# Residual rows copied to a scratch buffer in gather order for the expert phase, with the residual buffer lent to expert weights and refilled before the final add

A Trainium2 kernel in raw Bass, reviewed for correctness before it was run.

## The reference

~~~python
import jax
import jax.numpy as jnp
from jax import lax
import numpy as np
D_MODEL = 1024
BATCH = 1
SEQ = 256
DEPTH = 2
GRID_W = 64
HEAD_DIM = 64
RMS_EPS = 1e-6
NEG_INF = -1e30
Q_BLOCK = 128
A_HEADS = 4
NA_ROWS_MAX = 8
NA_COLS = 16
B_HEADS = 4
DILATED_BRANCHES = ((128, 1), (512, 4), (2048, 16))
C_HEADS = 8
C_KV_HEADS = 2
ROPE_THETA = 10000.0
A_W = A_HEADS * HEAD_DIM
B_W = B_HEADS * HEAD_DIM
C_W = C_HEADS * HEAD_DIM
C_KV_W = C_KV_HEADS * HEAD_DIM
MIX_W = A_W + B_W + C_W
IN_SPLITS = (A_W, A_W, A_W, B_W, B_W, B_W, C_W, C_KV_W, C_KV_W)
IN_COLS = sum(IN_SPLITS)
N_GROUPS = 4
EXPERTS_PER_GROUP = 8
N_EXPERTS = N_GROUPS * EXPERTS_PER_GROUP
TOP_K_IN_GROUP = 2
D_EXPERT = 512
MOE_BLOCK = 256
kernel_name = "hybrid_na_dilated_gqa_hiermoe_encoder"
def rms_norm(x, g):
    xf = x.astype(jnp.float32)
    y = xf * lax.rsqrt(jnp.mean(xf * xf, axis=-1, keepdims=True) + RMS_EPS)
    return (y * g.astype(jnp.float32)).astype(x.dtype)
def alibi_slopes(n):
    return jnp.exp2(-8.0 * jnp.arange(1, n + 1, dtype=jnp.float32) / n)
def axial_rope(x):
    b, s, h, d = x.shape
    n_freq = d // 4
    t = jnp.arange(s)
    inv_freq = ROPE_THETA ** (-jnp.arange(n_freq, dtype=jnp.float32) / n_freq)
    rows = (t // GRID_W).astype(jnp.float32)
    cols = (t % GRID_W).astype(jnp.float32)
    ang = jnp.stack([rows[:, None] * inv_freq, cols[:, None] * inv_freq], axis=1)
    cos = jnp.cos(ang)[None, :, None]
    sin = jnp.sin(ang)[None, :, None]
    xr = x.astype(jnp.float32).reshape(b, s, h, 2, 2, n_freq)
    x1, x2 = xr[..., 0, :], xr[..., 1, :]
    out = jnp.stack([x1 * cos - x2 * sin, x2 * cos + x1 * sin], axis=-2)
    return out.reshape(b, s, h, d).astype(x.dtype)
def neighbourhood_attention(q, k, v, rpb):
    bsz, s, h, hd = q.shape
    rows = s // GRID_W
    kh = min(NA_ROWS_MAX, rows)
    scale = hd ** -0.5
    qg = q.reshape(bsz, rows, GRID_W, h, hd)
    kg = k.reshape(bsz, rows, GRID_W, h, hd)
    vg = v.reshape(bsz, rows, GRID_W, h, hd)
    cols = jnp.arange(GRID_W)
    col_start = jnp.clip(cols - NA_COLS // 2, 0, GRID_W - NA_COLS)
    col_idx = col_start[:, None] + jnp.arange(NA_COLS)[None, :]
    dc = col_idx - cols[:, None]
    def row_block(args):
        r, q_row = args
        r0 = jnp.clip(r - kh // 2, 0, rows - kh)
        k_rows = lax.dynamic_slice_in_dim(kg, r0, kh, axis=1)
        v_rows = lax.dynamic_slice_in_dim(vg, r0, kh, axis=1)
        k_nb = k_rows[:, :, col_idx]
        v_nb = v_rows[:, :, col_idx]
        sc = jnp.einsum('bqhd,bkqjhd->bhqkj', q_row, k_nb,
                        preferred_element_type=jnp.float32) * scale
        dr = r0 + jnp.arange(kh) - r
        bias = rpb[:, (dr + NA_ROWS_MAX - 1)[None, :, None], (dc + NA_COLS - 1)[:, None, :]]
        sc = sc + bias.astype(jnp.float32)[None]
        p = jax.nn.softmax(sc.reshape(bsz, h, GRID_W, kh * NA_COLS), axis=-1)
        p = p.reshape(bsz, h, GRID_W, kh, NA_COLS).astype(v.dtype)
        return jnp.einsum('bhqkj,bkqjhd->bqhd', p, v_nb)
    out = lax.map(row_block, (jnp.arange(rows), qg.transpose(1, 0, 2, 3, 4)))
    return out.transpose(1, 0, 2, 3, 4).reshape(bsz, s, h * hd)
def dilated_attention(q, k, v):
    bsz, s, h, hd = q.shape
    scale = hd ** -0.5
    slopes = alibi_slopes(h)
    n_blocks = s // Q_BLOCK
    qb = q.reshape(bsz, n_blocks, Q_BLOCK, h, hd).transpose(1, 0, 2, 3, 4)
    def block(args):
        i, q_blk = args
        pos = i * Q_BLOCK + jnp.arange(Q_BLOCK)
        maxes, dens, nums = [], [], []
        for window, dil in DILATED_BRANCHES:
            half = window // (2 * dil)
            offs = dil * jnp.arange(-half, half + 1)
            kp = pos[:, None] + offs[None, :]
            valid = (kp >= 0) & (kp < s)
            kpc = jnp.clip(kp, 0, s - 1)
            k_sel = jnp.take(k, kpc, axis=1)
            v_sel = jnp.take(v, kpc, axis=1)
            sc = jnp.einsum('bqhd,bqjhd->bhqj', q_blk, k_sel,
                            preferred_element_type=jnp.float32) * scale
            sc = sc - slopes[:, None, None] * jnp.abs(offs).astype(jnp.float32)[None, None, :]
            sc = jnp.where(valid[None, None], sc, NEG_INF)
            m = jnp.max(sc, axis=-1)
            p = jnp.exp(sc - m[..., None])
            maxes.append(m)
            dens.append(jnp.sum(p, axis=-1))
            nums.append(jnp.einsum('bhqj,bqjhd->bhqd', p, v_sel.astype(jnp.float32)))
        m_all = jnp.max(jnp.stack(maxes), axis=0)
        wts = [jnp.exp(m - m_all) for m in maxes]
        num = sum(w[..., None] * n for w, n in zip(wts, nums))
        den = sum(w * d for w, d in zip(wts, dens))
        o = num / den[..., None]
        return o.transpose(0, 2, 1, 3).astype(q.dtype)
    out = lax.map(block, (jnp.arange(n_blocks), qb))
    return out.transpose(1, 0, 2, 3, 4).reshape(bsz, s, h * hd)
def gqa_attention(q, k, v):
    bsz, s, hq, hd = q.shape
    hkv = k.shape[2]
    grp = hq // hkv
    scale = hd ** -0.5
    n_blocks = s // Q_BLOCK
    qb = q.reshape(bsz, n_blocks, Q_BLOCK, hkv, grp, hd).transpose(1, 0, 2, 3, 4, 5)
    def block(q_blk):
        sc = jnp.einsum('bqkgd,bskd->bkgqs', q_blk, k,
                        preferred_element_type=jnp.float32) * scale
        p = jax.nn.softmax(sc, axis=-1).astype(v.dtype)
        return jnp.einsum('bkgqs,bskd->bqkgd', p, v)
    out = lax.map(block, qb)
    return out.transpose(1, 0, 2, 3, 4, 5).reshape(bsz, s, hq * hd)
def mixer_sublayer(x, norm_g, w_in, qk_g, rpb, mix_g, w_out):
    bsz, s, _ = x.shape
    h = rms_norm(x, norm_g)
    proj = h @ w_in
    qa, ka, va, qb, kb, vb, qc, kc, vc = jnp.split(proj, list(np.cumsum(IN_SPLITS)[:-1]), axis=-1)
    def heads(t):
        return t.reshape(bsz, s, t.shape[-1] // HEAD_DIM, HEAD_DIM)
    qa = rms_norm(heads(qa), qk_g[0, 0])
    ka = rms_norm(heads(ka), qk_g[0, 1])
    qb = rms_norm(heads(qb), qk_g[1, 0])
    kb = rms_norm(heads(kb), qk_g[1, 1])
    qc = axial_rope(rms_norm(heads(qc), qk_g[2, 0]))
    kc = axial_rope(rms_norm(heads(kc), qk_g[2, 1]))
    oa = neighbourhood_attention(qa, ka, heads(va), rpb)
    ob = dilated_attention(qb, kb, heads(vb))
    oc = gqa_attention(qc, kc, heads(vc))
    merged = jnp.concatenate([
        rms_norm(oa, mix_g[:A_W]),
        rms_norm(ob, mix_g[A_W:A_W + B_W]),
        rms_norm(oc, mix_g[A_W + B_W:]),
    ], axis=-1)
    return merged @ w_out
def hier_moe(h, w_rg, b_rg, w_re, b_re, w_gate, w_up, w_down):
    bsz, s, d = h.shape
    n = bsz * s
    xt = h.reshape(n, d)
    g_logits = jnp.dot(xt, w_rg, preferred_element_type=jnp.float32) + b_rg.astype(jnp.float32)
    g_prob = jax.nn.softmax(g_logits, axis=-1)
    grp = jnp.argmax(g_logits, axis=-1)
    p_grp = jnp.take_along_axis(g_prob, grp[:, None], axis=1)[:, 0]
    e_logits = (jnp.dot(xt, w_re, preferred_element_type=jnp.float32)
                + b_re.astype(jnp.float32)).reshape(n, N_GROUPS, EXPERTS_PER_GROUP)
    e_in = jnp.take_along_axis(e_logits, grp[:, None, None], axis=1)[:, 0]
    top_v, top_i = lax.top_k(e_in, TOP_K_IN_GROUP)
    gate = p_grp[:, None] * jax.nn.softmax(top_v, axis=-1)
    eid = (grp[:, None] * EXPERTS_PER_GROUP + top_i).reshape(-1).astype(jnp.int32)
    tok = jnp.repeat(jnp.arange(n, dtype=jnp.int32), TOP_K_IN_GROUP)
    wgt = gate.reshape(-1).astype(h.dtype)
    n_pairs = n * TOP_K_IN_GROUP
    cap = n_pairs + N_EXPERTS * MOE_BLOCK
    n_blk = cap // MOE_BLOCK
    order = jnp.argsort(eid)
    e_sorted = eid[order]
    counts = jnp.bincount(eid, length=N_EXPERTS)
    starts = jnp.cumsum(counts) - counts
    padded = (counts + MOE_BLOCK - 1) // MOE_BLOCK * MOE_BLOCK
    p_ends = jnp.cumsum(padded)
    p_starts = p_ends - padded
    dest = p_starts[e_sorted] + jnp.arange(n_pairs, dtype=jnp.int32) - starts[e_sorted]
    slot_tok = jnp.zeros((cap,), jnp.int32).at[dest].set(tok[order])
    slot_w = jnp.zeros((cap,), h.dtype).at[dest].set(wgt[order])
    blk_e = jnp.minimum(
        jnp.searchsorted(p_ends, jnp.arange(n_blk, dtype=jnp.int32) * MOE_BLOCK, side='right'),
        N_EXPERTS - 1)
    def expert_block(args):
        e, idx = args
        xb = xt[idx]
        return (jax.nn.silu(xb @ w_gate[e]) * (xb @ w_up[e])) @ w_down[e]
    y = lax.map(expert_block, (blk_e, slot_tok.reshape(n_blk, MOE_BLOCK))).reshape(cap, d)
    out = jnp.zeros_like(xt).at[slot_tok].add(y * slot_w[:, None])
    return out.reshape(bsz, s, d)
def setup_inputs(seed: int = 0) -> dict:
    key = jax.random.key(seed)
    ks = jax.random.split(key, 16)
    f32 = jnp.float32
    nrm = jax.random.normal
    return {
        "x": nrm(ks[0], (BATCH, SEQ, D_MODEL), f32),
        "norm1_g": 1.0 + 0.05 * nrm(ks[1], (DEPTH, D_MODEL), f32),
        "w_in": nrm(ks[2], (DEPTH, D_MODEL, IN_COLS), f32) * D_MODEL ** -0.5,
        "qk_norm_g": 1.0 + 0.05 * nrm(ks[3], (DEPTH, 3, 2, HEAD_DIM), f32),
        "na_rpb": 0.1 * nrm(ks[4], (DEPTH, A_HEADS, 2 * NA_ROWS_MAX - 1, 2 * NA_COLS - 1), f32),
        "mix_norm_g": 1.0 + 0.05 * nrm(ks[5], (DEPTH, MIX_W), f32),
        "w_out": nrm(ks[6], (DEPTH, MIX_W, D_MODEL), f32) * MIX_W ** -0.5,
        "norm2_g": 1.0 + 0.05 * nrm(ks[7], (DEPTH, D_MODEL), f32),
        "w_router_group": nrm(ks[8], (DEPTH, D_MODEL, N_GROUPS), f32) * D_MODEL ** -0.5,
        "b_router_group": 0.01 * nrm(ks[9], (DEPTH, N_GROUPS), f32),
        "w_router_expert": nrm(ks[10], (DEPTH, D_MODEL, N_EXPERTS), f32) * D_MODEL ** -0.5,
        "b_router_expert": 0.01 * nrm(ks[11], (DEPTH, N_EXPERTS), f32),
        "w_gate": nrm(ks[12], (DEPTH, N_EXPERTS, D_MODEL, D_EXPERT), f32) * D_MODEL ** -0.5,
        "w_up": nrm(ks[13], (DEPTH, N_EXPERTS, D_MODEL, D_EXPERT), f32) * D_MODEL ** -0.5,
        "w_down": nrm(ks[14], (DEPTH, N_EXPERTS, D_EXPERT, D_MODEL), f32) * D_EXPERT ** -0.5,
    }
def reference(x, norm1_g, w_in, qk_norm_g, na_rpb, mix_norm_g, w_out, norm2_g,
              w_router_group, b_router_group, w_router_expert, b_router_expert,
              w_gate, w_up, w_down):
    for l in range(DEPTH):
        x = x + mixer_sublayer(x, norm1_g[l], w_in[l], qk_norm_g[l], na_rpb[l],
                               mix_norm_g[l], w_out[l])
        x = x + hier_moe(rms_norm(x, norm2_g[l]), w_router_group[l], b_router_group[l],
                         w_router_expert[l], b_router_expert[l],
                         w_gate[l], w_up[l], w_down[l])
    return x
_drawn_inputs = setup_inputs
def setup_inputs(seed=0):
    import zlib
    import numpy as np
    out = dict(_drawn_inputs(seed))
    spreads = {}
    factors = {'b_router_group': 5.938, 'b_router_expert': 3.823}
    for name, (base, spread) in spreads.items():
        noise = np.random.default_rng([zlib.crc32(name.encode()), seed]).standard_normal(out[name].shape)
        drawn = base * np.exp(spread * noise) if base else spread * noise
        out[name] = jnp.asarray(drawn.astype(out[name].dtype))
    for name, factor in factors.items():
        out[name] = (out[name] * factor).astype(out[name].dtype)
    return out
~~~

## The kernel before

This version passed the check below.

Parts that the change does not touch are left out, as marked.

~~~python
from contextlib import ExitStack
import numpy as np
import concourse.bass as bass
from concourse import mybir
F32 = mybir.dt.float32
BF16 = mybir.dt.bfloat16
I32 = mybir.dt.int32
ALU = mybir.AluOpType
ACT = mybir.ActivationFunctionType
AX_X = mybir.AxisListType.X
P = 128
LAYERS = 2
SEQ, D = 256, 1024
TT = SEQ // P
KD = D // P
HD = 64
IN_COLS = 2304
EPS = 1e-6
BIG = 1e30
GRID = 64
SCALE = HD ** -0.5
GROUPS = ("C", "A", "B")
SEG0 = {"A": 0, "B": 768, "C": 1536}
SEG_COLS = 768
PARTS = {"C": ((512, 768), (0, 512)), "A": ((256, 768), (0, 256)), "B": ((256, 768), (0, 256))}
HEADS = {"C": (0, 8, 8, 2), "A": (10, 4, 14, 4), "B": (18, 4, 22, 4)}
NHEAD = 26
QUADS = [("C", 0, 0), ("C", 4, 0), ("C", 0, 1), ("C", 4, 1), ("A", 0, 0), ("A", 0, 1), ("B", 0, 0), ("B", 0, 1)]
NQ = len(QUADS)
CHUNKS = {"C": (0, 4, 4), "A": (4, 0, 2), "B": (6, 2, 2)}
OUTS = [(g, t, half) for g in GROUPS for t in range(2) for half in range(2)]
SUMS = [(g, t) for g in GROUPS for t in range(2)]
ROOTS = ("x0", "x1", "kC", "qC0", "qC1", "kA", "qA", "oC0", "kB", "qB", "oC1", "oA0", "oA1", "oB0", "oB1", "y0", "y1")
LENGTHS = ("kC", "qC0", "qC1", "kA", "qA", "kB", "qB")
TURNED = ("kC", "qC0", "qC1", "kA", "qA", "kB", "qB")
NG, NE, EPG = 4, 32, 8
DE = 512
KE = DE // P
PIECE = 2048
PIECES = 16
BESIDE = 7
AGAIN = 16
STATIC = (28, 29, 30, 31)
KINDS = [2, 2, 1, 1, 2] + [4] * 6
NS = len(STATIC)
NI = len(KINDS)
RANK0 = [sum(KINDS[:i]) for i in range(NI)]
TIME = [0, 1, 5, 2, 6, 3, 7, 4, 8, 9, 10]
PLACE = [P // n for n in KINDS]
ROUNDS = ("gate0", "gate1", "up0", "up1", "down0", "down1")
OUT_PIECES = (2, 3, 0, 1)
BESIDE_FREE = [("p_pv", 8, 24)] * 4 + [("p_logit", 2, 40), ("a_ms", 4, 41), ("p_pv", 8, 24)]
WHOLE_FROM = 3
TABLES, BIASES, TURNED_ROWS, EARLY = PIECES + 2, PIECES + 3, PIECES + 4, PIECES + 6
BESIDE_LAST = 7
HALVED = {(l, *key): 2 * l + n for l in range(LAYERS) for key, n in (((1, 5, 1), 1), ((2, 0, 0), 2), ((2, 0, 1), 2))}
def whole(i, r):
    return i >= WHOLE_FROM and (i < NI - 1 or r < 2)
def ring_plan():
    n_pieces = PIECES + BESIDE
    used, freed, when, plan = [0] * n_pieces, [None] * n_pieces, [0] * n_pieces, {}
    def take(key, n, done, time, allowed):
        starts = [i for i in allowed if i + n <= PIECES or n == 1 or n == 2 and i in (PIECES, TABLES)]
        pos = min(starts, key=lambda i: (max(when[i:i + n]), i))
        waits = {}
        for name, value in filter(None, freed[pos:pos + n]):
            waits[name] = max(value, waits.get(name, 0))
        if key in HALVED:
            used[pos] += 1
        for i in range(pos, pos + n):
            used[i] += i < pos + (2 if n == 3 else 1)
            freed[i], when[i] = done, time
        plan[key] = (pos, [used[i] for i in range(pos, pos + n)], sorted(waits.items()))
    ring, everything = range(PIECES), range(EARLY)
    for l in range(LAYERS):
        t0 = 1000 * l
        for g in range(3):
            take((l, "in", g), 3, ("p_proj", 12 * l + 4 * g + 4), t0 + 4 * g + 4, ring)
        for n, j in enumerate(OUT_PIECES):
            take((l, "out", j), 1, ("p_out", 12 * l + (4, 4, 8, 12)[n]), t0 + (16, 16, 26, 30)[n], ring)
        for n, (name, count, time) in enumerate(BESIDE_FREE):
            freed[PIECES + n], when[PIECES + n] = (name, (l + 1) * count), t0 + time
        for i, it in enumerate(TIME):
            q = l * NI + i
            for r, name in enumerate(ROUNDS):
                done = ("p_down", 2 * q + 2) if r == 5 else ("p_round", 5 * q + r + 1)
                for e in range(KINDS[it]):
                    allowed = [EARLY] if i == r == e == 0 else everything if i <= BESIDE_LAST else ring
                    if not whole(i, r):
                        take((l, i, r, e), 1, done, t0 + 100 + 10 * i + r, allowed)
# ... lines 91 to 94 left out
        for n in range(BESIDE):
            plan[l, "beside", PIECES + n] = freed[PIECES + n]
    return plan
PLAN = ring_plan()
PROJ = TT * IN_COLS
PROBT = TT * 512
KEYS = 6 * SEQ
QUERIES = 6 * SEQ
WORK = PROJ + PROBT + KEYS + QUERIES
def encoder(nc, a, out):
    ctx = ExitStack()
    with ctx:
        def sb(name, shape, dt=F32):
            return ctx.enter_context(nc.sbuf_tensor(name, shape, dt))
        def sem(name):
            return ctx.enter_context(nc.semaphore(name))
        ring = sb("ring", [P, PIECES * PIECE])
        x = sb("x", [P, TT, D])
        h = sb("h", [P, TT * D])
        hT = sb("hT", [P, KD, SEQ])
        work = sb("work", [P, WORK])
        kept = sb("kept", [P, 2 * PIECE])
        tables, biased = kept[:, 0:PIECE], kept[:, PIECE:2 * PIECE]
        gains = sb("gains", [P, 3 * KD])
        gain2 = sb("gain2", [P, LAYERS, KD])
# ... lines 120 to 143 left out
        code = sb("code", [P, NE + NS])
        item_off = sb("item_off", [P, NI])
        order = sb("order", [1, NE], I32)
        firsts = sb("firsts", [P, 2, TT, 8])
        spare = sb("spare", [P, 1])
        again = sb("again", [1, AGAIN + 1], I32)
        again_start = sb("again_start", [P, AGAIN])
        dil = tables[:, 0:4 * 3 * P].rearrange("p (h s) -> p h s", h=4)
        rope = tables[:, 4 * 3 * P:PIECE].rearrange("p (t n d) -> p t n d", t=TT, n=4)
        rel = biased[:, 0:4 * 6 * GRID].rearrange("p (h r c) -> p h r c", h=4, r=6)
        qkg = biased[:, 4 * 6 * GRID:4 * 6 * GRID + 6 * HD].rearrange("p (n d) -> p n d", n=6)
        both = biased[:, 4 * 6 * GRID + 6 * HD:PIECE].rearrange("p (n d) -> p n d", n=2)
        proj = work[:, 0:PROJ].rearrange("p (t c) -> p t c", t=TT)
        probT = work[:, PROJ:PROJ + PROBT].rearrange("p (k s) -> p k s", k=TT)
        keys = work[:, PROJ + PROBT:PROJ + PROBT + KEYS].rearrange("p (j s) -> p j s", j=6)
        queries = work[:, PROJ + PROBT + KEYS:WORK].rearrange("p (j s) -> p j s", j=6)
        hT_flat = hT[:].rearrange("p k s -> p (k s)")
        queries_b = hT_flat[:, 0:2 * SEQ].rearrange("p (j s) -> p j s", j=2)
        mixed = h[:].rearrange("p (c s) -> p c s", c=KD)
        qk_b = h[:, D:2 * D].rearrange("p (t c) -> p t c", t=TT)
        x_kc = x[:].rearrange("p t (c k) -> p t k c", k=KD)
        prob = [proj[:, :, c:c + 512].rearrange("p b (m s) -> p b m s", m=2) for c in (SEG0["C"], SEG0["B"])]
        turned_q = probT
        turned_k = keys[:, 2].rearrange("p (t c) -> p t c", t=TT)
        twice_k = keys[:, 4:6]
        k_c, q_a = proj[:, :, SEG0["C"] + 512:SEG0["C"] + 640], proj[:, :, 0:256]
        slots = [keys[:, 4], keys[:, 5], None, q_a[:, 0], q_a[:, 1], None, keys[:, 2], keys[:, 3]]
        def square_chunks(n):
            return k_c if slots[n] is None else slots[n].rearrange("p (c s) -> p c s", c=2)
        lengths = {"kC": h[:, 0:256].rearrange("p (t c) -> p t c", t=TT),
                   "qC0": h[:, 512:1024], "qC1": h[:, 0:512],
                   "kA": h[:, 1024:1536].rearrange("p (t c) -> p t c", t=TT),
                   "qA": h[:, 1536:2048].rearrange("p (t c) -> p t c", t=TT),
                   "kB": proj[:, :, 256:512], "qB": proj[:, :, 256:512]}
        staged = [queries.rearrange("p j s -> p (j s)"), hT_flat]
        flip = [s[0:GRID, 0:P] for s in staged]
        head_step = [250, 250]
        windows = [s[0:GRID, P:P + 3 * n + 250] for s, n in zip(staged, head_step)]
        gain_rows = [s[0:3 * KD, P + 3 * n + 250:2 * P + 3 * n + 250] for s, n in zip(staged, head_step)]
        beside = [work[:, 0:PIECE], work[:, PIECE:2 * PIECE], tables, biased, hT_flat, h[:], work[:, 2 * PIECE:3 * PIECE]]
        o = [2 * PIECE]
        def carve(n):
            o[0] += n
            return work[:, o[0] - n:o[0]]
        y = carve(D)
        hid = y[:, 0:DE]
        hidT = y[:, DE:2 * DE].rearrange("p (c s) -> p c s", c=KE)
        hot = carve(2 * TT * P).rearrange("p (n s) -> p n s", n=2 * TT)
        pickT = carve(TT * P).rearrange("p (t s) -> p t s", t=TT)
        pickw = carve(TT * P).rearrange("p (t s) -> p t s", t=TT)
        assert o[0] == 3 * PIECE
        pick = carve(TT * P).rearrange("p (t s) -> p t s", t=TT)
        xg = carve(KD * P).rearrange("p (k s) -> p k s", k=KD)
        lg, ra, rb = (carve(TT * 36).rearrange("p (t n) -> p t n", t=TT) for _ in range(3))
        oh = carve(2 * TT * NE).rearrange("p (c t n) -> p c t n", c=2, t=TT)
        oh1, oh2 = oh[:, 0], oh[:, 1]
        ohw = carve(2 * TT * NE).rearrange("p (c t n) -> p c t n", c=2, t=TT)
        chosen = carve(TT * NE // 2).bitcast(BF16).rearrange("p (t n) -> p t n", t=TT)
        beats = hot.rearrange("p n s -> p (n s)").rearrange("p (e f) -> p e f", f=NE)
        key, rank, base, cap, tmp1, tmp2, counts = (carve(NE) for _ in range(7))
# ... lines 204 to 208 left out
        over_key, over_rest, over_top = carve(NE + NS), carve(NE + NS), carve(AGAIN)
        over_int = carve(4 * AGAIN).bitcast(I32).rearrange("p (n j) -> p n j", n=4)
        over_yes = carve(AGAIN)
        over_n = carve(1)
        assert o[0] <= WORK
        bank = [ctx.enter_context(nc.psum_tensor(f"bank{i}", [P, 512], F32)) for i in range(8)]
        d_x = [sem(f"d_x{t}") for t in range(TT)]
        d_ident, d_gains, d_rel, d_mask, d_rope, d_qkg, d_route, d_gain2, d_const, d_out = (
            sem("d_" + n) for n in ("ident", "gains", "rel", "mask", "rope", "qkg", "route", "gain2", "const", "out"))
        d_lower = [sem("d_lower0"), sem("d_lower1")]
        d_last, d_dil, p_half = [sem("d_last0"), sem("d_last1")], sem("d_dil"), sem("p_half")
        landed = [sem(f"landed{i}") for i in range(PIECES + BESIDE)]
        p_gains, p_xT, p_proj, p_flip, p_turn, p_s, p_pt, p_pv, p_sum, p_out, p_yT, p_logit, p_rank = (
            sem("p_" + n) for n in ("gains", "xT", "proj", "flip", "turn", "s", "pt", "pv", "sum", "out", "yT", "logit", "rank"))
        p_gather, p_round, p_pickT, p_hidT, p_down, p_back = (
            sem("p_" + n) for n in ("gather", "round", "pickT", "hidT", "down", "back"))
        frees = {"p_proj": p_proj, "p_out": p_out, "p_round": p_round, "p_down": p_down, "p_pv": p_pv, "p_logit": p_logit}
        g_fold = sem("g_fold")
        a_ms, a_sq, a_turn, a_exp, a_pt, a_mixed, a_yT = (
            sem("a_" + n) for n in ("ms", "sq", "turn", "exp", "pt", "mixed", "yT"))
        frees["a_ms"] = a_ms
        a_rexp, a_silu, a_pickT, a_xg, a_hidT, a_y = (
            sem("a_" + n) for n in ("rexp", "silu", "pickT", "xg", "hidT", "y"))
        v_gains, v_xT, v_proj, v_rel, v_len, v_key, v_query, v_soft, v_norm, v_pt, v_sum, v_x, v_yT = (
            sem("v_" + n) for n in ("gains", "xT", "proj", "rel", "len", "key", "query", "soft", "norm", "pt", "sum", "x", "yT"))
        v_router, v_chosen, v_flags, v_order, v_step = (
            sem("v_" + n) for n in ("router", "chosen", "flags", "order", "step"))
        v_pick, v_pickw, v_xg, v_hid, v_y, v_istep = (sem("v_" + n) for n in ("pick", "pickw", "xg", "hid", "y", "istep"))
        v_back = [sem(f"v_back{n}") for n in range(4)]
        g_init, g_rstd, g_step, g_rope, g_route = (sem("g_" + n) for n in ("init", "rstd", "step", "rope", "route"))
        d_again = sem("d_again")
        r_pick, r_gather, r_xg, r_gate, r_up, r_silu, r_hid, r_hidT, r_hidT_out, r_pickT, r_pickT_out, r_down, r_y, r_back = (
            sem("r_" + n) for n in ("pick", "gather", "xg", "gate", "up", "silu", "hid", "hidT", "hidT_out", "pickT", "pickT_out",
                                    "down", "y", "back"))
        r_step, r_done = sem("r_step"), sem("r_done")
        seen = [sem(f"seen{i}") for i in range(5)]
        def group_in(l, g):
            pos = PLAN[l, "in", g][0]
            return ring[:, pos * PIECE:(pos + 3) * PIECE].rearrange("p (k c) -> p k c", k=KD)
        def rows(pos, k):
            piece = ring[:, pos * PIECE:(pos + 1) * PIECE] if pos < PIECES else beside[pos - PIECES]
            return piece.rearrange("p (k c) -> p k c", k=k)
        def rooted(l, name):
            return len(ROOTS) * l + ROOTS.index(name) + 1
        def need(eng, s, value):
            if value > 0:
                eng.wait_ge(s, value)
        def run_layers(eng, extra, mixers, first, item, rerun, seen_sem):
            eng.reg_mov(extra, 0)
# ... lines 258 to 272 left out
        apart = nc.dram_tensor("apart", (GRID, 4 * 250), F32, kind="Internal").ap()
        d_apart = sem("d_apart")
        block = ctx.enter_context(nc.Block())
        BACK = [(0, 0), (1, 0), (0, 1), (1, 1)]
# ... lines 277 to 299 left out
        def _(sp):
# ... lines 301 to 304 left out
            def kept_no_more(l, pos):
                name, value = PLAN[l, "beside", pos]
                sp.wait_ge(frees[name], value)
            def dil_load(l):
                if l:
                    kept_no_more(l - 1, TABLES)
                sp.dma_start(dil, a["c_dil"]).then_inc(d_dil, 16)
            def staged_loads(l):
                kept_no_more(l - 1, TURNED_ROWS)
                gain_loads(l)
                bias_loads(l)
# ... lines 316 to 330 left out
            def head_loads(l):
                if l:
                    kept_no_more(l - 1, TABLES)
                    kept_no_more(l - 1, BIASES)
                for half in range(2):
                    sp.dma_start(rope[:, :, 2 * half:2 * half + 2], a["c_rope"]).then_inc(d_rope, 16)
# ... lines 337 to 347 left out
            def piece_in(l, i, r, e, expert):
                pos, _, waits = PLAN[l, i, r, e]
                for name, value in waits:
                    sp.wait_ge(frees[name], value)
                w, k = weight(("w_gate", "w_up", "w_down")[r // 2], l, expert)
                half = r % 2
                sp.dma_start(rows(pos, k), w[:, 0, half * k:half * k + k]).then_inc(landed[pos], 16)
            def half_in(l, i, r, e, expert, half):
                pos, _, waits = PLAN[l, i, r, e]
                assert [name for name, _ in waits] == ["p_round"]
                if half == 0:
                    sp.wait_ge(p_half, HALVED[l, i, r, e])
                else:
                    for name, value in waits:
                        sp.wait_ge(frees[name], value)
                w, k = weight(("w_gate", "w_up", "w_down")[r // 2], l, expert)
                ks = slice(half * k // 2, (half + 1) * k // 2)
                sp.dma_start(rows(pos, k)[:, ks], w[:, 0, r % 2 * k + ks.start:r % 2 * k + ks.stop]).then_inc(landed[pos], 16)
            def whole_in(l, i, r, e, expert):
                pos, _, waits = PLAN[l, i, r, e]
                for name, value in waits:
                    sp.wait_ge(frees[name], value)
                w, k = weight(("w_gate", "w_up", "w_down")[r // 2], l, expert)
                two = (ring[:, pos * PIECE:(pos + 2) * PIECE] if pos < PIECES else work[:, 0:2 * PIECE] if pos == PIECES
                       else kept[:])
                sp.dma_start(two.rearrange("p (k c) -> p k c", k=2 * k), w[:, 0]).then_inc(landed[pos], 16)
            def lower_half_in(l, i, e, expert, part):
                pos, _, waits = PLAN[l, i, 5, e]
                if part == 0:
                    for name, value in waits:
                        sp.wait_ge(frees[name], value)
                w, k = weight("w_down", l, expert)
                ks, cols, done = [(slice(0, 2), slice(0, 512), landed[pos]), (slice(0, 1), slice(512, 1024), d_last[0])][part]
                sp.dma_start(rows(pos, k)[:, ks, cols], w[:, 0, k + ks.start:k + ks.stop, cols]).then_inc(done, 16)
            def mixers(l):
# ... lines 383 to 386 left out
                for g in range(3):
# ... lines 388 to 401 left out
                    lo = SEG0[GROUPS[g]]
                    pos, _, waits = PLAN[l, "in", g]
                    for name, value in waits:
                        sp.wait_ge(frees[name], value)
                    if g == 0:
                        for n, (c0, c1) in enumerate(PARTS["C"]):
# ... lines 408 to 418 left out
                for j in OUT_PIECES:
                    pos, _, waits = PLAN[l, "out", j]
                    for name, value in waits:
                        sp.wait_ge(frees[name], value)
                    src = a["w_out"][l:l + 1].rearrange("l (k p) c -> (l p) k c", k=KD)
                    sp.dma_start(rows(pos, 2), src[:, 2 * j:2 * j + 2]).then_inc(landed[pos], 16)
# ... lines 425 to 431 left out
            def item(l, i, q):
# ... lines 433 to 441 left out
                for r in range(6):
                    for e in range(n):
                        if i == r == e == 0:
                            continue
                        if early and PLAN[l, i, r, e][0] >= PIECES:
                            piece_in(l, 0, 0, 0, bass.ds(STATIC[0], 1))
                            early = False
# ... lines 449 to 480 left out
        def _(g):
# ... lines 482 to 490 left out
            def root(dst, src, least):
# ... lines 492 to 494 left out
                tt(dst, src, spread_to(mhalf, src), ALU.pow).then_inc(g_rstd, 1)
            def row_root(l, which, c, value):
                g.wait_ge(a_ms, value)
                root(rstd[:, c:c + 1], ms[:, c:c + 1], eps)
            def head_root(l, name, t=None):
# ... lines 500 to 555 left out
        def _(pe):
# ... lines 557 to 575 left out
            def project(l, i):
                name, t, (c0, c1) = unit(i)
                gi = i // 4
                pos, count, _ = PLAN[l, "in", gi]
                if i >= 2:
                    pe.wait_ge(v_proj, 12 * l + i - 1)
# ... lines 582 to 663 left out
            def values(l, n):
# ... lines 665 to 669 left out
                if g == "C":
                    for kt in range(TT):
                        for b in range(2):
                            last = matmul(bank[4][64 * b:64 * b + 64, 0:2 * P].rearrange("p (m s) -> p m s", m=2),
                                          quad_values(n, kt, 0), probT[:, kt].rearrange("p (m b s) -> p m b s", m=2, b=2)[:, :, b],
                                          start=(kt == 0), stop=(kt == 1))
                    last.then_inc(p_pv, 1)
                    return
                for m in range(2):
                    for kt in range(TT):
                        for b in range(2):
                            head = 2 * m + b
                            last = matmul(bank[4][64 * b:64 * b + 64, m * P:m * P + P], quad_values(n, kt, head),
                                          probT[:, kt, head * P:head * P + P], start=(kt == 0), stop=(kt == 1))
                last.then_inc(p_pv, 1)
            def squares(l, n):
                g, t = SUMS[n]
# ... lines 687 to 697 left out
            def out_product(l, n):
# ... lines 699 to 707 left out
                for c in range(count):
                    pos, landings, _ = PLAN[l, "out", (chunk0 + c) // 2]
                    if t == half == 0 and c % 2 == 0:
                        pe.wait_ge(landed[pos], 16 * landings[0])
# ... lines 712 to 720 left out
            def logits(l, t):
                pe.wait_ge(v_yT, 2 * l + t + 1)
                pe.wait_ge(a_yT, 2 * l + t + 1)
                for k in range(KD):
                    last = matmul(bank[4 + 2 * t][:, 0:36], hT[:, k, t * P:t * P + P],
                                  w_route[:, k, :], start=(k == 0), stop=(k == KD - 1))
                last.then_inc(p_logit, 1)
            def mixers(l):
                if l == 0:
# ... lines 730 to 816 left out
            def gathers(done, banks, lo=0, hi=KD):
                for k in range(lo, hi):
                    for t in range(TT):
                        last = nc.tensor.matmul(bank[banks[k // 4]][:, k % 4 * P:k % 4 * P + P], x_kc[:, t, k, :], pick[:, t, :],
                                                start=(t == 0), stop=(t == TT - 1))
                    if k % 4 == 3:
                        last.then_inc(done, 1)
            def gather_low(i, q):
                pe.wait_ge(v_pick, q + 1)
                if i >= 2:
                    pe.wait_ge(a_y, q - 1)
                gathers(p_gather, pair(i), 0, KD // 2)
            def gather_high(i, q):
                if i >= 2:
                    pe.wait_ge(v_y, q - 1)
                if i:
                    pe.wait_ge(a_pickT, q)
                gathers(p_gather, pair(i), KD // 2, KD)
            def gather(i, q):
                gather_low(i, q)
                gather_high(i, q)
            def first(l):
                gather(0, l * NI)
            hidc = hid.rearrange("p (f c) -> p c f", c=KE)
            def item(l, i, q):
                n_e, w = KINDS[TIME[i]], PLACE[TIME[i]]
                b0, b1 = pair(i)
                other = pair(i + 1)
                def round_of(r, banks, lhs, done):
                    k_count = KE if r >= 4 else KD
                    for e in range(n_e):
                        pos, count, _ = PLAN[l, i, r, e]
                        if count:
                            pe.wait_ge(landed[pos], 16 * count[0])
                    for n, b in enumerate(banks):
                        for kk in range(k_count // 2):
                            k = r % 2 * k_count // 2 + kk
                            for e in range(n_e):
                                pos = PLAN[l, i, r, e][0]
                                last = nc.tensor.matmul(bank[b][e * w:e * w + w, :], lhs[:, k, e * w:e * w + w],
                                                        rows(pos, k_count // 2)[:, kk, n * 512:n * 512 + 512],
                                                        start=(k == 0), stop=(k == k_count - 1))
                            if i == 0 and r < 2 and kk == 1:
# ... lines 860 to 862 left out
                def lower_rows(half, ks):
                    for kk in ks:
                        for e in range(n_e):
                            pos, count, _ = PLAN[l, i, 5, e]
                            if half == kk == 0:
                                for f in range(n_e if e == 0 else 0):
                                    pe.wait_ge(landed[PLAN[l, i, 5, f][0]], 16 * PLAN[l, i, 5, f][1][0])
                            if half and e == 0:
                                pe.wait_ge(d_last[kk], 16 * n_e * (l + 1))
# ... lines 872 to 970 left out
        def _(act):
            extra = act.alloc_register("act_extra")
            activation, copy = nc.scalar.activation, nc.scalar.copy
            def turned(l, name):
                return len(TURNED) * l + TURNED.index(name) + 1
            def mean_squares(t, c):
                activation(h[:, t * D:t * D + D], x[:, t, :], ACT.Square, scale=D ** -0.5, accum_out=ms[:, c:c + 1]).then_inc(a_ms, 1)
            def x_squares(l, t):
                if l == 0:
# ... lines 980 to 1000 left out
            def keys_turned(l, gi):
                name = "k" + GROUPS[gi]
                act.wait_ge(p_turn, turned(l, name))
                copy(keys[:, 2 * gi:2 * gi + 2, :].rearrange("p k s -> p (k s)"), bank[5][:, :]).then_inc(a_turn, 1)
            def queries_c_turned(l, t):
                act.wait_ge(p_turn, turned(l, ("qC0", "qC1")[t]))
                copy(queries[:, 0:4, t * P:t * P + P], bank[4 + t][:, :].rearrange("p (k s) -> p k s", k=4)).then_inc(a_turn, 1)
            def queries_turned(l, gi):
                act.wait_ge(p_turn, turned(l, ("qA", "qB")[gi - 1]))
                dst = queries[:, 4:6, :] if gi == 1 else queries_b
                copy(dst.rearrange("p k s -> p (k s)"), bank[5][:, :]).then_inc(a_turn, 1)
            def exponentials(l, n):
                g, _, t = QUADS[n]
# ... lines 1014 to 1025 left out
            def softmax_copied(l, n):
                act.wait_ge(p_pt, 2 * NQ * l + 2 * n + 1)
                if n:
                    act.wait_ge(p_pv, NQ * l + n)
                copy(probT[:, 0, :], bank[2 * (n % 2)][:, :]).then_inc(a_pt, 1)
            def heads_mixed(l, n):
                g, _, t = QUADS[n]
                chunk = quad_chunk(n)
                act.wait_ge(p_pv, NQ * l + n + 1)
                if n == 5:
                    act.wait_ge(p_sum, 6 * l + 2)
                for m in range(2):
                    gain = KD + (chunk + m + 4) % KD
                    nc.scalar.mul(mixed[:, chunk + m, t * P:t * P + P], bank[4][:, m * P:m * P + P], gains[:, gain:gain + 1])
                activation(square_chunks(n), bank[4][:, 0:256].rearrange("p (c s) -> p c s", c=2), ACT.Square,
                           scale=(CHUNKS[g][2] * P) ** -0.5).then_inc(a_mixed, 1)
            def routed_rows(l, t):
                act.wait_ge(v_x, 12 * l + 10 + 2 * t)
                mean_squares(t, 2 + t)
                act.wait_ge(p_yT, 4 * l + 2 * t + 2)
                copy(hT[:, 4:8, t * P:t * P + P], bank[2 * t + 1][:, :].rearrange("p (k s) -> p k s", k=4)).then_inc(a_yT, 1)
            def mixers(l):
                if l == 0:
                    act.wait_ge(g_init, 4)
                x_squares(l, 0)
                x_squares(l, 1)
                activation(spare[:], one[:], ACT.Exp)
                head_squares(l, 0)
                head_squares(l, 1)
                head_squares(l, 2)
                keys_turned(l, 0)
                head_squares(l, 3)
                queries_c_turned(l, 0)
                head_squares(l, 4)
                queries_c_turned(l, 1)
                exponentials(l, 0)
                exponentials(l, 1)
                head_squares(l, 5)
                softmax_copied(l, 0)
                head_squares(l, 6)
                heads_mixed(l, 0)
                softmax_copied(l, 1)
# ... lines 1068 to 1077 left out
                softmax_copied(l, 3)
                heads_mixed(l, 3)
                exponentials(l, 4)
                head_squares(l, 10)
                keys_turned(l, 2)
                exponentials(l, 5)
                head_squares(l, 11)
                softmax_copied(l, 4)
                queries_turned(l, 2)
                heads_mixed(l, 4)
                softmax_copied(l, 5)
                exponentials(l, 6)
                heads_mixed(l, 5)
                exponentials(l, 7)
                softmax_copied(l, 6)
                heads_mixed(l, 6)
                softmax_copied(l, 7)
                heads_mixed(l, 7)
                routed_rows(l, 0)
                routed_rows(l, 1)
                act.wait_ge(v_router, l + 1)
                activation(ra[:, :, 32:36], ra[:, :, 32:36], ACT.Exp)
                activation(col[:, 4, :], col[:, 3, :], ACT.Exp).then_inc(a_rexp, 1)
            def last_rows_in(l):
                i, n = NI - 1, KINDS[TIME[NI - 1]]
                act.wait_ge(v_order, 2 * l + 2)
                act.sem_inc(seen[4], 1)
                for e in range(n):
                    r = RANK0[TIME[i]] + e
                    expert = act.value_load(order[0:1, r:r + 1], min_val=0, max_val=NE - 1)
                    pos, _, waits = PLAN[l, i, 5, e]
                    for name, value in waits:
                        act.wait_ge(frees[name], value)
                    w = a["w_down"][l:l + 1, bass.ds(expert, 1)].rearrange("l e (p k) c -> p (l e) k c", k=KE)
                    act.dma_start(rows(pos, 2)[:, 1:2, 512:1024], w[:, 0, 3:4, 512:1024]).then_inc(d_last[1], 16)
            def gathered(i, q):
                act.wait_ge(p_gather, 2 * q + 2)
                for k in range(4, KD):
                    last = nc.scalar.mul(xg[:, k, :], bank[pair(i)[1]][:, (k - 4) * P:(k - 3) * P], gain2[:, q // NI, k:k + 1])
                last.then_inc(a_xg, 1)
            def first(l):
                gathered(0, l * NI)
            def item(l, i, q):
                b0, b1 = pair(i)
                if i == NI - 1:
                    gathered(i, q)
                act.wait_ge(p_pickT, q + 1)
                nc.scalar.copy(pickT.rearrange("p t s -> p (t s)"), bank[pair(i + 1)[1]][:, 0:2 * P]).then_inc(a_pickT, 1)
                act.wait_ge(p_round, 5 * q + 2)
                nc.scalar.activation(hid, bank[b0][:, :], ACT.Silu).then_inc(a_silu, 1)
                if i == NI - 1:
                    act.wait_ge(p_round, 5 * q + 3)
                    last_rows_in(l)
                act.wait_ge(p_hidT, q + 1)
                nc.scalar.copy(hidT.rearrange("p c s -> p (c s)"), bank[b0][:, :]).then_inc(a_hidT, 1)
                if i < NI - 2:
                    act.wait_ge(p_round, 5 * q + 4)
                    gathered(i + 1, q + 1)
                act.wait_ge(p_down, 2 * q + 1)
                nc.scalar.copy(y[:, 0:512], bank[b0][:, :]).then_inc(a_y, 1)
            def rerun(l, j, x0):
                act.wait_ge(r_gate, x0 + 1)
                nc.scalar.activation(hid, bank[6][:, :], ACT.Silu).then_inc(r_silu, 1)
            run_layers(act, extra, mixers, first, item, rerun, seen[2])
        @block.vector
        def _(dve):
            extra = dve.alloc_register("dve_extra")
            dve.sem_inc(r_done, 1)
            steps, places = [0], [0]
            tt, ts, stt = nc.vector.tensor_tensor, nc.vector.tensor_scalar, nc.vector.scalar_tensor_tensor
            def link(ins):
                steps[0] += 1
                ins.then_inc(v_step, 1)
                dve.wait_ge(v_step, steps[0])
            def seated(ins):
                places[0] += 1
                ins.then_inc(v_istep, 1)
                dve.wait_ge(v_istep, places[0])
            def wide(ap, n):
                return ap.unsqueeze(len(ap.shape)).broadcast_to(list(ap.shape) + [n])
            def over(ap, axis, n):
# ... lines 1159 to 1271 left out
            def softmax_copied(l, n):
                dve.wait_ge(p_pt, 2 * NQ * l + 2 * n + 2)
                if n:
                    dve.wait_ge(p_pv, NQ * l + n)
                nc.vector.tensor_copy(probT[:, 1, :], bank[2 * (n % 2) + 1][:, :]).then_inc(v_pt, 1)
            def sum_raised(l, n):
# ... lines 1278 to 1385 left out
            def router(l, t):
                dve.wait_ge(p_logit, 2 * l + t + 1)
                dve.wait_ge(d_route, 64 * (l + 1))
                dve.wait_ge(g_rstd, rooted(l, ("y0", "y1")[t]))
# ... lines 1390 to 1513 left out
            def item(l, i, q):
# ... lines 1515 to 1520 left out
                    dve.wait_ge(p_pickT, q + 1)
                    picks(i + 1, q + 1)
                    if i == 1:
                        list_again(l)
                if i == NI - 1 and l < LAYERS - 1:
                    gains_turned(l + 1, other[0])
                    for hd in range(2):
                        biases(l + 1, hd, other[1 - hd])
                dve.wait_ge(a_silu, q + 1)
                dve.wait_ge(p_round, 5 * q + 4)
                tt(hid, hid, bank[b1][:, :], ALU.mult).then_inc(v_hid, 1)
                if i < NI - 2:
                    copy_gathered(i + 1, q + 1)
                if i == NI - 1 and l < LAYERS - 1:
                    for hd in range(2, 4):
                        biases(l + 1, hd, other[3 - hd])
                if i < NI - 1:
                    dve.wait_ge(p_down, 2 * q + 2)
                    nc.vector.tensor_copy(y[:, 512:1024], bank[b1][:, :]).then_inc(v_y, 1)
                    return
                for n, (t, half) in enumerate(BACK):
                    if n == 2:
                        dve.wait_ge(p_down, 2 * q + 2)
                        nc.vector.tensor_copy(y[:, 512:1024], bank[b1][:, :]).then_inc(v_y, 1)
                    dve.wait_ge(p_back, 4 * q + n + 1)
                    xs = x[:, t, half * 512:half * 512 + 512]
                    tt(xs, xs, bank[SUM0 + n][:, :], ALU.add).then_inc(v_back[n], 1)
            def rerun(l, j, x0):
                expert = dve.value_load(again[0:1, bass.ds(j, 1)], min_val=0, max_val=NE - 1)
                dve.wait_ge(p_back, 4 * ((l + 1) * NI - 1))
                nc.vector.tensor_copy(rgc[:, :, 0:1], rg[:, :, bass.ds(expert, 1)]).then_inc(r_step, 1)
                dve.wait_ge(r_step, x0 * 2 + 1)
                tt(rgc[:, 0:TT, 1], rgc[:, 0:TT, 0], again_start[:, bass.ds(j, 1)].broadcast_to([P, TT]), ALU.subtract).then_inc(r_step, 1)
                dve.wait_ge(r_step, x0 * 2 + 2)
                for t in range(TT):
                    ts(pick[:, t], iota[:, 0:P], rgc[:, t, 1:2], rstd[:, 2 + t:3 + t], ALU.is_equal, ALU.mult)
                    last = ts(pickw[:, t], iota[:, 0:P], rgc[:, t, 1:2], rgc[:, TT + t, 0:1], ALU.is_equal, ALU.mult)
                last.then_inc(r_pick, 1)
                dve.wait_ge(r_gather, x0 * 2 + 2)
                for n in range(2):
                    last = tt(xg[:, 4 * n:4 * n + 4, :], bank[n][:, :].rearrange("p (k s) -> p k s", k=4),
# ... lines 1562 to 1577 left out
_INS = ["x", "norm1_g", "w_in", "qk_norm_g", "na_rpb", "mix_norm_g", "w_out", "norm2_g", "w_router_group",
        "b_router_group", "w_router_expert", "b_router_expert", "w_gate", "w_up", "w_down"]
def shape_constants():
# ... lines 1581 to 1596 left out
    return {
        "c_rope": np.ascontiguousarray(rope, np.float32), "c_colmask": colmask.astype(np.float32),
        "c_flip": np.tile(np.eye(GRID, dtype=np.float32)[::-1], (1, 2)),
        "c_ident": np.eye(P, dtype=np.float32), "c_dil": dil.astype(np.float32),
        "c_tri": np.triu(np.ones((P, P)), 1), "c_ones": np.ones((P, P)),
        "c_iota": np.tile(np.arange(SEQ, dtype=np.float32), (P, 1)),
        "c_rev": np.tile(np.concatenate([np.arange(4, 0, -1), np.arange(32, 0, -1)]).astype(np.float32), (P, 1)),
    }
def kernel(**inputs):
# ... lines 1606 to 1614 left out
    for name, value in list({n: inputs[n] for n in _INS}.items()) + list(consts.items()):
        v = np.ascontiguousarray(value)
        arrays[f"in_{name}"] = v
        aps[name] = nc.dram_tensor(f"in_{name}", v.shape, _mybir.dt.from_np(v.dtype), kind="ExternalInput").ap()
    out = nc.dram_tensor("out", (1, SEQ, D), _mybir.dt.float32, kind="ExternalOutput").ap()
# ... lines 1620 to 1623 left out
~~~

## The change

The gather matmuls read the residual stream `x` through a view that steps eight elements. The new version has ScalarE copy `x` into `h` in `(t k c)` order, so each stationary block of 128 columns is contiguous. Since `h` is then occupied, the weight piece that used to land there lands in `x` instead. ScalarE copies the rows back into `x` near the end of the expert phase, before VectorE adds the expert sums.

~~~diff
--- before.py
+++ after.py
@@ -48,11 +48,11 @@
 TIME = [0, 1, 5, 2, 6, 3, 7, 4, 8, 9, 10]
 PLACE = [P // n for n in KINDS]
 ROUNDS = ("gate0", "gate1", "up0", "up1", "down0", "down1")
 OUT_PIECES = (2, 3, 0, 1)
-BESIDE_FREE = [("p_pv", 8, 24)] * 4 + [("p_logit", 2, 40), ("a_ms", 4, 41), ("p_pv", 8, 24)]
+BESIDE_FREE = [("p_pv", 8, 24)] * 4 + [("p_logit", 2, 40), ("a_rows", TT, 41), ("p_pv", 8, 24)]
 WHOLE_FROM = 3
-TABLES, BIASES, TURNED_ROWS, EARLY = PIECES + 2, PIECES + 3, PIECES + 4, PIECES + 6
+TABLES, BIASES, TURNED_ROWS, ROWS, EARLY = PIECES + 2, PIECES + 3, PIECES + 4, PIECES + 5, PIECES + 6
 BESIDE_LAST = 7
 HALVED = {(l, *key): 2 * l + n for l in range(LAYERS) for key, n in (((1, 5, 1), 1), ((2, 0, 0), 2), ((2, 0, 1), 2))}
 def whole(i, r):
     return i >= WHOLE_FROM and (i < NI - 1 or r < 2)
@@ -160,9 +160,9 @@
         hT_flat = hT[:].rearrange("p k s -> p (k s)")
         queries_b = hT_flat[:, 0:2 * SEQ].rearrange("p (j s) -> p j s", j=2)
         mixed = h[:].rearrange("p (c s) -> p c s", c=KD)
         qk_b = h[:, D:2 * D].rearrange("p (t c) -> p t c", t=TT)
-        x_kc = x[:].rearrange("p t (c k) -> p t k c", k=KD)
+        x_kc = h[:].rearrange("p (t k c) -> p t k c", t=TT, k=KD)
         prob = [proj[:, :, c:c + 512].rearrange("p b (m s) -> p b m s", m=2) for c in (SEG0["C"], SEG0["B"])]
         turned_q = probT
         turned_k = keys[:, 2].rearrange("p (t c) -> p t c", t=TT)
         twice_k = keys[:, 4:6]
@@ -179,9 +179,9 @@
         flip = [s[0:GRID, 0:P] for s in staged]
         head_step = [250, 250]
         windows = [s[0:GRID, P:P + 3 * n + 250] for s, n in zip(staged, head_step)]
         gain_rows = [s[0:3 * KD, P + 3 * n + 250:2 * P + 3 * n + 250] for s, n in zip(staged, head_step)]
-        beside = [work[:, 0:PIECE], work[:, PIECE:2 * PIECE], tables, biased, hT_flat, h[:], work[:, 2 * PIECE:3 * PIECE]]
+        beside = [work[:, 0:PIECE], work[:, PIECE:2 * PIECE], tables, biased, hT_flat, x[:].rearrange("p t d -> p (t d)"), work[:, 2 * PIECE:3 * PIECE]]
         o = [2 * PIECE]
         def carve(n):
             o[0] += n
             return work[:, o[0] - n:o[0]]
@@ -225,9 +225,10 @@
         frees = {"p_proj": p_proj, "p_out": p_out, "p_round": p_round, "p_down": p_down, "p_pv": p_pv, "p_logit": p_logit}
         g_fold = sem("g_fold")
         a_ms, a_sq, a_turn, a_exp, a_pt, a_mixed, a_yT = (
             sem("a_" + n) for n in ("ms", "sq", "turn", "exp", "pt", "mixed", "yT"))
-        frees["a_ms"] = a_ms
+        a_rows, a_again = sem("a_rows"), sem("a_again")
+        frees["a_rows"] = a_rows
         a_rexp, a_silu, a_pickT, a_xg, a_hidT, a_y = (
             sem("a_" + n) for n in ("rexp", "silu", "pickT", "xg", "hidT", "y"))
         v_gains, v_xT, v_proj, v_rel, v_len, v_key, v_query, v_soft, v_norm, v_pt, v_sum, v_x, v_yT = (
             sem("v_" + n) for n in ("gains", "xT", "proj", "rel", "len", "key", "query", "soft", "norm", "pt", "sum", "x", "yT"))
@@ -835,8 +836,9 @@
             def gather(i, q):
                 gather_low(i, q)
                 gather_high(i, q)
             def first(l):
+                pe.wait_ge(a_rows, TT * (l + 1))
                 gather(0, l * NI)
             hidc = hid.rearrange("p (f c) -> p c f", c=KE)
             def item(l, i, q):
                 n_e, w = KINDS[TIME[i]], PLACE[TIME[i]]
@@ -1043,8 +1045,15 @@
                 act.wait_ge(v_x, 12 * l + 10 + 2 * t)
                 mean_squares(t, 2 + t)
                 act.wait_ge(p_yT, 4 * l + 2 * t + 2)
                 copy(hT[:, 4:8, t * P:t * P + P], bank[2 * t + 1][:, :].rearrange("p (k s) -> p k s", k=4)).then_inc(a_yT, 1)
+            def rows_copied(l, t):
+                copy(x_kc[:, t], x[:, t].rearrange("p (c k) -> p k c", k=KD)).then_inc(a_rows, 1)
+            def rows_back(l):
+                name, value = PLAN[l, "beside", ROWS]
+                act.wait_ge(frees[name], value)
+                for t in range(TT):
+                    copy(x[:, t].rearrange("p (c k) -> p k c", k=KD), x_kc[:, t]).then_inc(a_again, 1)
             def mixers(l):
                 if l == 0:
                     act.wait_ge(g_init, 4)
                 x_squares(l, 0)
@@ -1094,8 +1103,10 @@
                 softmax_copied(l, 7)
                 heads_mixed(l, 7)
                 routed_rows(l, 0)
                 routed_rows(l, 1)
+                rows_copied(l, 0)
+                rows_copied(l, 1)
                 act.wait_ge(v_router, l + 1)
                 activation(ra[:, :, 32:36], ra[:, :, 32:36], ACT.Exp)
                 activation(col[:, 4, :], col[:, 3, :], ACT.Exp).then_inc(a_rexp, 1)
             def last_rows_in(l):
@@ -1134,8 +1145,10 @@
                     act.wait_ge(p_round, 5 * q + 4)
                     gathered(i + 1, q + 1)
                 act.wait_ge(p_down, 2 * q + 1)
                 nc.scalar.copy(y[:, 0:512], bank[b0][:, :]).then_inc(a_y, 1)
+                if i == NI - 2:
+                    rows_back(l)
             def rerun(l, j, x0):
                 act.wait_ge(r_gate, x0 + 1)
                 nc.scalar.activation(hid, bank[6][:, :], ACT.Silu).then_inc(r_silu, 1)
             run_layers(act, extra, mixers, first, item, rerun, seen[2])
@@ -1537,8 +1550,9 @@
                 if i < NI - 1:
                     dve.wait_ge(p_down, 2 * q + 2)
                     nc.vector.tensor_copy(y[:, 512:1024], bank[b1][:, :]).then_inc(v_y, 1)
                     return
+                dve.wait_ge(a_again, TT * (l + 1))
                 for n, (t, half) in enumerate(BACK):
                     if n == 2:
                         dve.wait_ge(p_down, 2 * q + 2)
                         nc.vector.tensor_copy(y[:, 512:1024], bank[b1][:, :]).then_inc(v_y, 1)
~~~

## The check

The check is the build for the chip, then a run in the instruction-level simulator with its race detector on. The run must end, and the outputs must be finite and agree with the reference within bounds. The ways it can end:

A. it passes
B. a data race: two accesses to the same memory (SBUF, PSUM or DRAM) that nothing orders, a PSUM bank conflict among them
C. a semaphore race: a wait that different increments can meet, or an increment or clear that is not ordered with a wait and can change what the wait sees
D. deadlock or hang: instructions wait on each other for ever, whether the build finds the cycle, the simulator stops, or the run times out
E. NaN or inf turns up in an output or on the way
F. wrong values: finite, but they differ from the reference by more than the check allows
G. a read of memory that was never written or still holds another tile's data, or an access out of bounds
H. the build refuses the kernel: no space, an operand or instruction that the hardware rules do not allow, or a check of the builder such as low-precision accumulation
I. the chip stops the program with an error

## The review, before the run

**Layout.** The old view gave `x_kc[p,t,k,c] = x[p,t,8c+k]`. The new `x_kc` is `h` split as `(t k c)`, offset `1024t + 128k + c`. `rows_copied` writes `x_kc[:, t]` from `x[:, t].rearrange("p (c k) -> p k c", k=KD)`, both `[128, 8, 128]`. `rows_back` is the exact inverse. Both are fp32 copies, so values do not change. The two calls fill all 2048 columns of `h`, so nothing unwritten is read.

**x lent to the weight DMA.** SP may write `x` once `a_rows >= 2(l+1)`. Earlier users of `x` are:
- VectorE's adds: `routed_rows(l, 1)` waits for `v_x >= 12l+12`, all twelve.
- PE's transposes: the same function waits for `p_yT >= 4l+4`, all four.
- ScalarE's `mean_squares`: earlier in the same queue. The kernel already lets the last instruction's increment cover earlier ones (`last.then_inc(r_pick, 1)`).

After that only the final `BACK` adds use `x` as data. The per-item sums stay in PSUM, because `item` returns early for `i < NI - 1`.

**Plan.** The time stays 41 and only the name and count change, so `ring_plan` picks the same positions. `half_in` asserts that its waits are only `p_round`; that outcome is unchanged. `ROWS` = 21, and `PLAN[l, "beside", 21]` exists because `BESIDE` = 7 covers 16..22. `a_rows` is in `frees`.

**x refilled.** `rows_back` waits for the last plan entry of piece 21. Whole pieces may use only `PIECES` or `TABLES` outside the ring, so 21 is used by no item after 2. ScalarE reaches `rows_back` at item 9, so the wait is already near satisfied. PE waited for each landing before reading, so the DMA writes are ordered too. The next layer's weight write into `x` needs `a_rows >= 2(l+2)`.

**Final add.** VectorE waits for `a_again >= 2(l+1)`; two increments per layer match. The copy-back does not depend on VectorE's last item, so there is no cycle.

**h during the expert phase.** PE waits for `a_rows` in `first(l)` before its first gather; later gathers follow in PE order. All PE reads of `mixed` ended before `v_x = 12l+12`. The next layer overwrites `h` in `x_squares`, which needs the updated `x`, hence PE's last `p_back`, which follows every gather. ScalarE's read of `h` in `rows_back` is ordered after its own write through PE's wait on `a_rows` and PE's later increment.

**Rerun.** Its wait `p_back >= 4*((l+1)*NI - 1)` places it after every item but the last. `h` still holds the old rows there, and restoring `x` first does not disturb it. The SP rerun body is not shown; a weight destination in `h` or `x` would break it.

**Deadlock.** SP now waits for `a_rows` instead of the fourth `a_ms` of the layer. The added dependency is PE's last transposes, which the `p_logit` free of `hT` already needs.

**Build.** There is no new SBUF. The semaphores come to about 132. The new strided operand has three dimensions.

**Least trusted place.** `mean_squares(t, 2 + t)` writes its discarded squares into `h[:, t*D:t*D+D]`, and `rows_copied` overwrites the same bytes with no semaphore wait on that result. Neither the `v_x` nor the `p_yT` waits follow `a_ms`. This is write after write on one in-order queue, with no reader between. VectorE's `link` shows that a same-engine read after write needs a wait; a streaming engine retires writes in order, and the last-instruction increments rely on that. It fails only if the race detector also demands a wait for same-engine output overlap.

Chances: A 0.74, B 0.14, C 0.02, D 0.03, E 0.01, F 0.03, G 0.01, H 0.02, I 0.00.

Forecast: A

## The result

The version failed with a data race.

~~~text
RaceCondition: Single-core race (core 0)
WRITE(h) without proper synchronization with prior op WRITE(h) which is Activation instruction #87, but this WRITE is only synchronized with Activation instructions through #86.
Prior Instruction I-6033 : ACT Activation wait:S[v_x]>=10 out=[dt.float32@h_set:[[2048, 128], [1, 1024]], dt.float32@ms_set+2:[[10, 128], [1, 1]]] in=[dt.float32@x_set:[[2048, 128], [1, 1024]], 0, 0.03125, 0] func=ActivationFunctionType.Square  update:S[a_ms]++1
Current Instruction I-6040 : ACT TensorCopy out=[dt.float32@h_set:[[2048, 128], [1, 1024]]] in=[dt.float32@x_set:[[2048, 128], [1, 8], [8, 128]]]  update:S[a_rows]++1
~~~

## The repair

A later version passed the same check. Against the failing version:

~~~diff
--- before.py
+++ after.py
@@ -1041,18 +1041,19 @@
                     nc.scalar.mul(mixed[:, chunk + m, t * P:t * P + P], bank[4][:, m * P:m * P + P], gains[:, gain:gain + 1])
                 activation(square_chunks(n), bank[4][:, 0:256].rearrange("p (c s) -> p c s", c=2), ACT.Square,
                            scale=(CHUNKS[g][2] * P) ** -0.5).then_inc(a_mixed, 1)
             def routed_rows(l, t):
                 act.wait_ge(v_x, 12 * l + 10 + 2 * t)
                 mean_squares(t, 2 + t)
                 act.wait_ge(p_yT, 4 * l + 2 * t + 2)
                 copy(hT[:, 4:8, t * P:t * P + P], bank[2 * t + 1][:, :].rearrange("p (k s) -> p k s", k=4)).then_inc(a_yT, 1)
             def rows_copied(l, t):
+                act.wait_ge(a_ms, 4 * l + 3 + t)
                 copy(x_kc[:, t], x[:, t].rearrange("p (c k) -> p k c", k=KD)).then_inc(a_rows, 1)
             def rows_back(l):
                 name, value = PLAN[l, "beside", ROWS]
                 act.wait_ge(frees[name], value)
                 for t in range(TT):
                     copy(x[:, t].rearrange("p (c k) -> p k c", k=KD), x_kc[:, t]).then_inc(a_again, 1)
             def mixers(l):
                 if l == 0:
                     act.wait_ge(g_init, 4)
~~~

## Why

**The two writers of `h`.** In `routed_rows`, `mean_squares(t, 2 + t)` runs `activation(h[:, t*D:t*D+D], x[:, t, :], ACT.Square, ...)`. Only its sum in `ms` is wanted, but the instruction also writes 1024 squares into columns `1024t..1024t+1023` of `h`.

The change redefines `x_kc` as a view of `h`. The new `rows_copied` then writes `x_kc[:, t]`, which is the same 1024 columns. Both writers are ScalarE instructions, and no wait between them covers the first one.

**The message.** The prior instruction waits for `v_x >= 10` and puts its sum in `ms` column 2. With `12 * l + 10 + 2 * t` and `2 + t`, that is layer 0, `t = 0`. The current instruction copies `x` with pattern `[1, 8], [8, 128]` into the first 1024 columns of `h` and increments `a_rows`, so it is `rows_copied(0, 0)`.

The square is Activation instruction #87, and the copy is known to follow only those through #86. In code order the ScalarE instruction just before that square is the last one of `heads_mixed(l, 7)`. The waits on `v_x` and `p_yT` therefore appear to lead back to ScalarE's mixed heads and stop there. Part of that chain is in lines left out.

The squares' own completion comes back to ScalarE only later. GpSimd's `row_root` waits on `a_ms` and signals `g_rstd`. VectorE's `router` waits on `g_rstd`, and ScalarE then waits on `v_router`. The new copies stand before `act.wait_ge(v_router, l + 1)`, so that path is too late for them.

**What the change took away.** Before it, the next borrower of `h` after the squares was a weight DMA, and `("a_ms", 4, 41)` made SP wait for the fourth `a_ms` of the layer. The change moves that DMA to `x` and replaces the entry with `("a_rows", TT, 41)`. The new first writer of `h`, `rows_copied`, did not inherit the `a_ms` wait.

**The repair.** It is one line, `act.wait_ge(a_ms, 4 * l + 3 + t)`, at the head of `rows_copied`. The old entry of four `a_ms` per layer fits two squares of the input rows and two of the routed rows. The routed row for `t = 0` is then increment `4l+3`, and the one for `t = 1` is `4l+4`. Each copy now waits for the square that wrote the same half.

The wait cannot hang, because both increments come from instructions earlier on the same queue. It is a real ordering on the completion of the first write, not a change that hides the overlap. Nothing else differs between the failing and the passing version, so this line alone decides the outcome. That run also found no fault in the loan of `x` or in the `a_again` refill.

**Not settled.** The run stopped at `t = 0`. That `t = 1` would have been reported too follows from the same lines but was not run. Moving `rows_copied` below the `v_router` wait might also have ordered the writes; this was not run, and the lines that decide it are partly left out.

## On a chip

Nothing shown settles harm on the chip: if late squares landed over the copied rows, the gathers would read squares in place of residual values. The Trainium skill's PSUM page calls the ScalarE queue strict FIFO. Its VectorE page measures that order on one engine does not protect a read after a write, but neither page measures two ScalarE writes to the same SBUF bytes with other instructions between them, as the code has here.

## The review in hindsight

The review found the exact pair of writes and named it as the least trusted place, then forecast A with 0.14 on B. The step that went wrong is to let this stand in for a wait: "a streaming engine retires writes in order, and the last-instruction increments rely on that." A line such as `last.then_inc(r_pick, 1)` helps a party that waits on `r_pick`, directly or through other engines. `rows_copied` had no wait of its own, and no earlier wait on its queue reached the square, so retirement in order gave it no ordering that the detector counts.

The review also noted under Deadlock that SP "now waits for `a_rows` instead of the fourth `a_ms`", and used that only to look for cycles. The replaced entry `("a_ms", 4, 41)` was the guard on the write to `h` that followed the squares. Asking which new writer of `h` took over that guard would have shown that none did.

The closing condition, that it fails only if the detector demands a wait for same-engine overlap, was the right question. It was left open rather than closed by a line of code.

## What to carry to other kernels

When a buffer changes its role, take each semaphore wait that guarded its old next writer and find the line that gives the same wait to the new one. Count discarded outputs as writes: an activation run only for its accumulated sum still fills its main output. Program order on ScalarE did not satisfy this race detector for two overlapping writes to SBUF. Such a later write needs a wait that reaches the earlier one, directly or through other engines, or an explicit drain between the two.
